# A change to a kernel

A Trainium2 kernel in raw Bass. Each change is traced through the code before it is run; then its result is given, and at the end why.

## The inputs

From the reference program:

~~~python
D_MODEL = 1024
BATCH = 1
SEQ = 256
DEPTH = 1
DEC_BATCH = 1
DEC_SEQ = 1024
PAST_LEN = 256
GRID_W = 64
ROPE_THETA = 10000.0
NORM_EPS = 1e-6
MLA_HEADS = 4
QK_NOPE = 128
QK_ROPE = 64
V_HEAD = 128
Q_LORA = 384
KV_LORA = 256
MLA_WIDTH = MLA_HEADS * V_HEAD
SSM_HEADS = 8
SSM_HEAD_DIM = 64
SSM_WIDTH = SSM_HEADS * SSM_HEAD_DIM
SSM_GROUPS = 2
D_STATE = 128
D_CONV = 3
CHUNK = 128
CONV_DIM = SSM_WIDTH + 2 * SSM_GROUPS * D_STATE
MIX_WIDTH = MLA_WIDTH + SSM_WIDTH
IN_WIDTH = Q_LORA + KV_LORA + QK_ROPE + SSM_WIDTH + CONV_DIM + 2 * SSM_HEADS
D_FF = -(-8 * D_MODEL // (3 * 256)) * 256
Q_BLOCK = 128
kernel_name = "hybrid_mla_ssd_prefix_dit_step"
_drawn_inputs = setup_inputs
def setup_inputs(seed: int = 0) -> dict:
    key = jax.random.key(seed)
    ks = iter(jax.random.split(key, 32))
    nrm = lambda shape, s=1.0: jax.random.normal(next(ks), shape, jnp.float32) * s
    gain = lambda shape: 1.0 + 0.1 * jax.random.normal(next(ks), shape, jnp.float32)
    u = jax.random.uniform(next(ks), (DEPTH, 2, SSM_HEADS), jnp.float32)
    dt0 = jnp.exp(u * (math.log(0.1) - math.log(0.001)) + math.log(0.001))
    dt_bias = dt0 + jnp.log(-jnp.expm1(-dt0))
    a_log = jnp.log(jax.random.uniform(next(ks), (DEPTH, 2, SSM_HEADS), jnp.float32, 1.0, 16.0))
    return {
        "x_prompt": nrm((BATCH, SEQ, D_MODEL)),
        "x_sample": nrm((DEC_BATCH, DEC_SEQ, D_MODEL)),
        "cache_ckv": nrm((DEC_BATCH, DEPTH, PAST_LEN, KV_LORA)),
        "cache_krope": nrm((DEC_BATCH, DEPTH, PAST_LEN, QK_ROPE)),
        "state_ssm": nrm((DEC_BATCH, DEPTH, 2, SSM_HEADS, SSM_HEAD_DIM, D_STATE), 0.1),
        "c": nrm((DEC_BATCH, D_MODEL)),
        "c_ctx": nrm((D_MODEL,)),
        "w_mod": nrm((DEPTH, D_MODEL, 6 * D_MODEL), D_MODEL ** -0.5),
        "b_mod": nrm((DEPTH, 6 * D_MODEL), 0.01),
        "g_pre_mix": gain((DEPTH, D_MODEL)),
        "g_post_mix": gain((DEPTH, D_MODEL)),
        "w_in": nrm((DEPTH, D_MODEL, IN_WIDTH), D_MODEL ** -0.5),
        "g_q": gain((DEPTH, Q_LORA)),
        "w_uq": nrm((DEPTH, Q_LORA, MLA_HEADS * (QK_NOPE + QK_ROPE)), Q_LORA ** -0.5),
        "g_kv": gain((DEPTH, KV_LORA)),
        "w_ukv": nrm((DEPTH, KV_LORA, MLA_HEADS * (QK_NOPE + V_HEAD)), KV_LORA ** -0.5),
        "conv_w": nrm((DEPTH, D_CONV, CONV_DIM), D_CONV ** -0.5),
        "conv_b": nrm((DEPTH, CONV_DIM), 0.01),
        "dt_bias": dt_bias,
        "a_log": a_log,
        "d_skip": gain((DEPTH, SSM_HEADS)),
        "g_ssm_out": gain((DEPTH, SSM_WIDTH)),
        "w_out": nrm((DEPTH, MIX_WIDTH, D_MODEL), MIX_WIDTH ** -0.5),
        "g_pre_ffn": gain((DEPTH, D_MODEL)),
        "g_post_ffn": gain((DEPTH, D_MODEL)),
        "w_gate": nrm((DEPTH, D_MODEL, D_FF), D_MODEL ** -0.5),
        "w_up": nrm((DEPTH, D_MODEL, D_FF), D_MODEL ** -0.5),
        "w_down": nrm((DEPTH, D_FF, D_MODEL), D_FF ** -0.5),
    }
def setup_inputs(seed=0):
    import zlib
    import numpy as np
    out = dict(_drawn_inputs(seed))
    spreads = {}
    factors = {'cache_ckv': 5.022,
     'cache_krope': 8.0,
     'b_mod': 3.304,
     'g_q': 8.0,
     'conv_b': 4.158,
     'd_skip': 22.349,
     'state_ssm': 53.891}
    for name, (base, spread) in spreads.items():
        noise = np.random.default_rng([zlib.crc32(name.encode()), seed]).standard_normal(out[name].shape)
        drawn = base * np.exp(spread * noise) if base else spread * noise
        out[name] = __import__('jax').numpy.asarray(drawn.astype(out[name].dtype))
    for name, factor in factors.items():
        out[name] = (out[name] * factor).astype(out[name].dtype)
    return out
~~~

## The kernel

This version passes the check below. Parts that the changes do not touch are left out, as marked.

~~~python
import itertools
from contextlib import ExitStack
import concourse.bass as bass
from concourse import mybir
P = 128
F32 = mybir.dt.float32
F32R = mybir.dt.float32r
BF16 = mybir.dt.bfloat16
ALU = mybir.AluOpType
ACT = mybir.ActivationFunctionType
AX_X = mybir.AxisListType.X
D = 1024
KD = D // P
N_LAT, N_PROMPT, N_CACHE = 1024, 256, 256
T = N_LAT + N_PROMPT
NT = T // P
NT_LAT = N_LAT // P
BLOCKS = [(0, 512), (512, 512), (1024, 256)]
# ... lines 19 to 21 left out
KQ, KKV = Q_LORA // P, KV_LORA // P
# ... lines 23 to 47 left out
class Chain:
    def __init__(self, eng, sem):
        self.eng, self.sem, self.n = eng, sem, 0
    def mark(self, ins):
        ins.then_inc(self.sem, 1)
        self.n += 1
    def wait(self, back=0):
        self.eng.wait_ge(self.sem, self.n - back)
    def link(self, ins):
        self.mark(ins)
        self.wait()
# ... lines 59 to 87 left out
class Turn:
    def __init__(self, L, xn, banks, full, hT_hi, hT_lo, scale_col, shift_col):
        self.L, self.xn, self.banks, self.full = L, xn, banks, full
        self.hi, self.lo, self.a, self.s = hT_hi, hT_lo, scale_col, shift_col
# ... lines 92 to 94 left out
    def pe(self, pe, n, normed):
        b, k = self.steps[n]
        t0, w = BLOCKS[b][0] // P, BLOCKS[b][1] // P
        if k == 0:
            pe.wait_ge(normed, t0 + w)
        if n >= 2:
            pe.wait_ge(self.modulated, n - 1)
        for i in range(w):
            mm = pe.transpose(self.banks(n)[:, i * P:(i + 1) * P], self.xn[:, t0 + i, k * P:(k + 1) * P], self.L.ident)
        mm.then_inc(self.transposed, 1)
    def act(self, act, n, scaled):
        b, k = self.steps[n]
        w, g = BLOCKS[b][1], int(BLOCKS[b][0] >= N_LAT)
        if b == 0:
            act.wait_ge(scaled, k + 1)
        act.wait_ge(self.transposed, n + 1)
        if n >= 2:
            act.wait_ge(self.h_ready, n - 1)
        act.activation(self.full[:, n % 2, :w], self.banks(n)[:, :w], ACT.Identity,
                       bias=self.s[:, k, g:g + 1], scale=self.a[:, k, g:g + 1]).then_inc(self.modulated, 1)
    def dve(self, dve, n):
        b, k = self.steps[n]
        c0, w = BLOCKS[b]
        dve.wait_ge(self.modulated, n + 1)
        dve.tensor_copy(self.hi[:, k, c0:c0 + w], self.full[:, n % 2, :w]).then_inc(self.rounded, 1)
        dve.wait_ge(self.rounded, n + 1)
        dve.tensor_tensor(self.lo[:, k, c0:c0 + w], self.full[:, n % 2, :w],
                          self.hi[:, k, c0:c0 + w].bitcast(F32), ALU.subtract).then_inc(self.h_ready, 1)
class NormStage:
    def __init__(self, L, small, xn, junk):
# ... lines 125 to 128 left out
        self.squared, self.meansq, self.rstd_ready, self.xn_ready = (
            L.sem(f"n1_{n}") for n in ("squared", "meansq", "rstd_ready", "xn_ready"))
# ... lines 131 to 133 left out
    def load(self, eng, tile, t):
        eng.dma_start(self.xn[:, t, :], tile).then_inc(self.x_loaded[self.group(t)], 16)
    def act_square(self, act, t):
        act.wait_ge(self.x_loaded[self.group(t)], 16 if t < 8 else 32)
        if t >= 1:
            act.wait_ge(self.squared, t)
        act.activation(self.junk, self.xn[:, t, :], ACT.Square, accum_out=self.ssq[:, t:t + 1]).then_inc(self.squared, 1)
# ... lines 141 to 144 left out
    def dve_mean(self, dve, t):
        dve.wait_ge(self.squared, t + 1)
        dve.tensor_scalar(self.ms[:, t:t + 1], self.ssq[:, t:t + 1], 1.0 / D, EPS, ALU.mult,
                          ALU.add).then_inc(self.meansq, 1)
    def dve_scale(self, dve, t):
        dve.wait_ge(self.rstd_ready, t + 1)
        dve.tensor_scalar(self.xn[:, t, :], self.xn[:, t, :], self.rstd[:, t:t + 1], None,
                          ALU.mult).then_inc(self.xn_ready, 1)
class FirstMod:
    QUARTER = P // 4
    def __init__(self, L, raw, banks, psC, rows):
        self.L, self.raw, self.banks, self.psC, self.rows = L, raw, banks, psC, rows
        self.loaded = [L.sem(f"m1_w_loaded{i}") for i in range(KD)]
        self.product, self.row_ready, self.turned, self.col_ready, self.scaled = (
            L.sem(f"m1_{n}") for n in ("product", "row_ready", "turned", "col_ready", "scaled"))
    def load(self, eng, k):
        half = KD // 2 * MOD_W
        for h in range(2):
            eng.dma_start(self.raw(k)[:, h, :], self.L.dram["w_mod"][k][:, h * half:(h + 1) * half]
                          ).then_inc(self.loaded[k], 16)
# ... lines 165 to 174 left out
    def act_row(self, act, k):
        act.wait_ge(self.product, k + 1)
        if k >= 2:
            act.wait_ge(self.turned, k - 1)
        act.activation(self.rows[:, k % 2, :], self.banks[k % 2][:, :MOD_W], ACT.Copy).then_inc(self.row_ready, 1)
# ... lines 180 to 187 left out
    def dve_col(self, dve, k):
        both = slice(k, k + KD + 1, KD)
        L = self.L
        dve.wait_ge(self.turned, k + 1)
        dve.tensor_tensor(L.mod[:, both, :], self.psC[:, 0:4].rearrange("p (s g) -> p s g", s=2),
                          across(L.cols[:, C_BMOD + k:C_BMOD + k + KD + 1:KD], 2), ALU.add).then_inc(self.col_ready, 1)
        dve.wait_ge(self.col_ready, k + 1)
        dve.scalar_tensor_tensor(L.scale1[:, k, :], L.mod[:, KD + k, :], 1.0,
                                 L.cols[:, C_GPRE + k:C_GPRE + k + 1].to_broadcast([P, 2]), ALU.add, ALU.mult
                                 ).then_inc(self.scaled, 1)
class ModStage:
    QUARTER = P // 4
    def __init__(self, L, st, tag, first, last, banks, depth, slots):
        self.L, self.first, self.last, self.banks, self.depth, self.slots = L, first, last, banks, depth, slots
# ... lines 202 to 216 left out
    def load(self, eng, j):
        i = j - self.first
        r = i % self.depth
        if i >= self.depth:
            eng.wait_ge(self.product, i + 1 - self.depth)
        eng.dma_start(flat(self.ring[:, r, :, :]), self.L.dram["w_mod"][j]).then_inc(self.loaded[r], 16)
# ... lines 223 to 228 left out
        for first in (0, 4):
# ... lines 230 to 253 left out
    def dve_col(self, dve, j):
        i = j - self.first
        dve.wait_ge(self.turned, i + 1)
        if self.is_gate(j):
            n = self.n_gates(j)
            if n >= 2:
                dve.wait_ge(self.row_out[n % 2], 16 * (n // 2))
            dve.tensor_copy(self.gate[:, n % 2, :], self.psC[0:2, :MOD_W]).then_inc(self.col_ready, 1)
        else:
            dve.tensor_tensor(self.L.mod[:, 2 * j:2 * j + 2, :], self.psC[:, 0:4].rearrange("p (s g) -> p s g", s=2),
                              across(self.L.cols[:, C_BMOD + 2 * j:C_BMOD + 2 * j + 2], 2),
                              ALU.add).then_inc(self.col_ready, 1)
# ... lines 266 to 270 left out
def split3(pe, out, w_hi, w_lo, x_hi, x_lo, first, last, onto=False):
    pe.matmul(out, w_hi, x_hi, start=first, stop=False, skip_group_check=onto)
    pe.matmul(out, w_hi, x_lo, start=False, stop=False, skip_group_check=onto)
    return pe.matmul(out, w_lo, x_hi, start=False, stop=last, skip_group_check=onto)
# ... lines 275 to 279 left out
def phase_front(L):
    nc = L.nc
    L.next_phase()
    with ExitStack() as st:
        raw = L.sb(st, "win_raw", [P, 2, KD, P])
        w_hi = L.sb(st, "win_hi", [P, 2, KD, P], F32R)
        w_lo = L.sb(st, "win_lo", [P, 2, KD, P], F32R)
        conv = L.sb(st, "conv_acc", [P, T])
# ... lines 288 to 290 left out
        rope_p = L.sb(st, "rope_prompt", [P, N_PROMPT])
# ... lines 292 to 298 left out
        psP = L.ps(st, "psP", [P, 2, 3, 512])
# ... lines 300 to 313 left out
        L.rows = in_hi
        L.last_mixed, L.st_out = in_hi[:, 4:8, (NT - 1) * P:NT * P], st_in
        L.table = at("rope_table", "hT_lo", 6 * T * 4, [P, T])
        L.wq_raw = at("wq_raw", "hT_lo", 7 * T * 4, [P, KQ, 256])
        L.wk_raw = at("wk_raw", "hT_lo", 7 * T * 4 + KQ * 1024, [P, KKV, P])
        L.wv_raw = at("wv_raw", "cache_in", 4096, [P, KKV, 256])
        L.early = [L.home["hT_hi"], L.home["hT_hi"] + 4 * T * 4, L.home["hT_lo"] + 6 * T * 4, L.home["hT_lo"] + 7 * T * 4,
                   L.home["hT_lo"] + 7 * T * 4 + KQ * 1024, L.home["cache_in"] + 4096]
# ... lines 322 to 326 left out
        cb = at("cb", "m2_w_hi", 14336, [P, 2, P])
        assert L.home["hT_lo"] == L.home["hT_hi"] + KD * T * 4
        staged = at("w_mod_staged", "hT_hi", 0, [P, 2, KD, T])
        L.cond_q = at("cond_q", "m2_w_lo", 0, [P, KD, P // 4])
        first_rows = at("m1_rows", "m2_row", 0, [P, 2, MOD_W])
        first = FirstMod(L, lambda k: staged[:, :, k, 0:KD // 2 * MOD_W], (mod.psM[:, 0, :], psP[:, 0, 1, :]),
                         mod.psC, first_rows)
        norm = NormStage(L, norm_small, L.xn, at("n1_junk", "cache_turned", 0, [P, D])[:])
        def turn_bank(n):
# ... lines 336 to 343 stand in the diff
         ip_consts, squares, summed, kvn_ready, qn_ready, out_copied) = (L.sem("ip_" + n) for n in (
             "win_hi", "win_lo", "used", "act_read", "dve_read", "conv_ready", "conv_read", "dve", "act", "mod_scale",
             "c_loaded", "t_loaded", "consts", "squares", "summed", "kvn_ready", "qn_ready", "out_copied"))
        kv_stored, kr_stored, q_stored, cache_stored, out_stored = (L.own_sem("ip_" + n) for n in (
            "kv_stored", "kr_stored", "q_stored", "cache_stored", "out_stored"))
        u_loaded = [L.own_sem(f"ss_u{i}") for i in range(2)]
        mix_stored, fin_out = (L.own_sem("ss_" + n) for n in ("mix_stored", "fin_out"))
        L.w_early, L.cache_in, L.kr_in = (L.own_sem("at_" + n) for n in ("w_early", "cache_in", "kr_in"))
        L.q_in, L.kv_in = ([L.own_sem(f"at_{n}_in{b}") for b in range(3)] for n in ("q", "kv"))
        L.mix_stored, L.fin_out = mix_stored, fin_out
# ... lines 354 to 363 left out
        table = L.dtT
# ... lines 365 to 370 left out
        pack = conv[:].rearrange("p (i c k) -> p i c k", i=2, c=NT)
# ... lines 372 to 376 left out
        U_PIECES = [(which, c) for which in range(2) for c in range(0, NT, 2)]
        U_AT = {("q", 1): ((0, 1), (), (2, 3)), ("q", 2): ((4, 5), (6, 7), (8, 9))}
        U_BY = {("q", 1): 4, ("q", 2): 10}
        (swapped, dt_copied, dt_turned, dt_pe, dt_act, dt_dve, fch, packed, pack_clear, u_turned, u_read) = (
            L.sem("dt_" + n) for n in ("swapped", "copied", "turned", "pe", "act", "dve", "feats", "packed", "clear",
# ... lines 382 to 389 left out
        midway = lambda m: MODS[number[m]][0:1] if number.get(m) in MIDWAY else ()
        after = lambda m: MODS.get(number.get(m), ())[len(midway(m)):]
        splits = lambda m: SPLIT_AT.get(number.get(m), ())
# ... lines 393 to 411 left out
        def columns(m):
            ct = number.get(m)
# ... lines 414 to 416 left out
        def until(eng, m):
            eng.wait_ge(used, m + 1)
        def bank(m):
            return psP[:, m % 2, :, :]
        @block.sync
        def _(sp):
            def load(ct):
                if ct >= 2:
                    sp.wait_ge(lo_ready, ct - 1)
                sp.dma_start(raw[:, ct % 2, :, :], L.dram["w_in"][ct]).then_inc(loaded[ct % 2], 16)
            def x_load(t):
# ... lines 428 to 446 stand in the diff
            sp.dma_start(cc[:], L.dram["cache_ckv"][0, 0].rearrange("(a p) n -> p a n", p=P)).then_inc(c_loaded, 16)
            for r in range(2):
                sp.dma_start(cr[:, :, r, :], L.dram["cache_krope"][0, 0].rearrange("(a p) n -> p a n", p=P)
                             ).then_inc(c_loaded, 16)
            mod.load(sp, MOD_EARLY)
            for ct in range(N_TILES + N_Z - 2):
                nxt = tiles[ct + 1] if ct + 1 < N_TILES else None
                for n in midway(nxt):
                    mod.load(sp, MOD_EARLY + n)
                load(ct + 2)
                for n in after(nxt):
                    if n >= 1:
                        mod.load(sp, MOD_EARLY + n)
# ... lines 460 to 465 left out
            for dst, name in ((L.table, "rope_table"), (L.wq_raw, "w_uq"), (L.wk_raw, "w_uk"), (L.wv_raw, "w_uv")):
                src = L.dram[name] if name == "rope_table" else L.dram[name][0]
                sp.dma_start(dst[:], src).then_inc(L.w_early, 16)
# ... lines 469 to 483 left out
        def _(pool):
            pool.memset(norm.neghalf, -0.5).then_inc(ip_consts, 1)
# ... lines 486 to 488 left out
            for t in range(NT):
                norm.pool_rstd(pool, t)
            for m, (kind, i) in enumerate(SEQUENCE):
                if kind == "kv" and i == 1:
                    until(pool, place["fold", 0])
                    pool.memset(conv[:], 0.0).then_inc(pack_clear, 1)
# ... lines 495 to 528 left out
            p.link(pool.memset(nh[:], -0.5))
# ... lines 530 to 537 left out
            def rstd(c):
                pool.wait_ge(squared, c + 1)
                p.link(pool.tensor_scalar(ms[:, c:c + 1], ss[:, c:c + 1], 1.0 / SW, EPS, ALU.mult, ALU.add))
# ... lines 541 to 562 left out
        def _(act):
            chain = Chain(act, ach)
            def split(ct):
                act.wait_ge(loaded[ct % 2], 16 * (ct // 2 + 1))
                if not for_tile(ct):
                    n = ct - N_TILES
                    act.wait_ge(mod.product, last_mod)
                    act.activation(flat(wz_hi[:, 2 * n:2 * n + 2, :]), flat(raw[:, ct % 2, :, :]), ACT.Copy
                                   ).then_inc(hi_ready, 1)
                    return
                if ct >= 2:
                    until(act, tiles[ct - 2])
                act.activation(w_hi[:, ct % 2, :, :], raw[:, ct % 2, :, :], ACT.Copy).then_inc(hi_ready, 1)
            def square(src, dst):
# ... lines 577 to 596 stand in the diff
                turn.act(act, n, first.scaled)
            act.wait_ge(ip_consts, 3)
            for m, (kind, i) in enumerate(SEQUENCE):
                for ct in splits(m):
                    split(ct)
                src = flat(bank(m))[:, 0:T]
                if kind == "rope":
                    until(act, m)
                    act.wait_ge(turn.h_ready, 24)
                    act.activation(conv[64:128, :], src[0:64, :], ACT.Copy).then_inc(swapped, 1)
                    act.activation(dt_raw[64:80, :], src[64:80, :], ACT.Copy).then_inc(dt_copied, 1)
                if kind == "xbc":
# ... lines 609 to 619 left out
                    act.activation(L.xbcT[:, i, :], conv[:], ACT.Silu,
# ... lines 621 to 625 left out
                if kind == "kv":
                    chain.link(act.activation(L.xbcT[:, 6 + i, :], src, ACT.Copy))
                    act.sem_inc(act_read, 1)
                    square(6 + i, i)
                elif kind == "q":
# ... lines 631 to 635 left out
                    chain.link(act.activation(L.xbcT[:, 3 + i, :], src, ACT.Copy))
# ... lines 637 to 640 left out
                elif kind in ("sumkv", "sumq"):
# ... lines 642 to 645 left out
                    act.activation(L.xbcT[:, 2, :], src, ACT.Sqrt, bias=eps[:],
# ... lines 647 to 649 left out
                elif kind == "cache":
                    chain.link(act.activation(flat(cst[:, 0:2, :]), bank(m)[:, 0, :], ACT.Copy))
                    chain.link(act.activation(cst[:, 2, :], bank(m)[:, 1, 0:N_CACHE], ACT.Copy))
# ... lines 653 to 658 left out
                elif kind == "fold":
                    act.activation(L.xbcT[:, 2, :], src, ACT.Copy).then_inc(act_read, 1)
# ... lines 661 to 731 left out
        def _(dve):
            chain = Chain(dve, dch)
            def split(ct):
                dve.wait_ge(hi_ready, ct + 1)
                if not for_tile(ct):
                    n = ct - N_TILES
                    dve.wait_ge(mod.product, last_mod)
                    dve.tensor_tensor(flat(wz_lo[:, 2 * n:2 * n + 2, :]), flat(raw[:, ct % 2, :, :]),
                                      flat(wz_hi[:, 2 * n:2 * n + 2, :]).bitcast(F32), ALU.subtract
                                      ).then_inc(lo_ready, 1)
                    return
                dve.tensor_tensor(w_lo[:, ct % 2, :, :], raw[:, ct % 2, :, :],
                                  w_hi[:, ct % 2, :, :].bitcast(F32), ALU.subtract).then_inc(lo_ready, 1)
# ... lines 745 to 747 left out
            def invert(m, cols=slice(0, T)):
                dve.wait_ge(act_read, reads(m, False))
                chain.link(dve.reciprocal(L.xbcT[:, 2, cols], L.xbcT[:, 2, cols]))
# ... lines 751 to 756 left out
            def decays():
                dve.wait_ge(dt_turned, 1)
                f.link(dve.tensor_tensor(v, in_dt(psD), row(L.cols[:, C_DB:C_DB + 16]), ALU.add))
# ... lines 760 to 763 left out
                f.mark(dve.scalar_tensor_tensor(cq, w, 1.0, e, ALU.subtract, ALU.subtract))
                f.link(dve.tensor_scalar(t3, w, 0.5, -1.5, ALU.mult, ALU.add))
                f.link(dve.tensor_tensor(cq, cq, t3, ALU.mult))
                dve.wait_ge(dt_act, 3)
                f.link(dve.tensor_tensor(lw, lw, cq, ALU.add))
                f.link(dve.scalar_tensor_tensor(dt, v, 0.0, lw, ALU.max, ALU.add))
                dve.scalar_tensor_tensor(da, dt, -1.0, row(rate[:]), ALU.mult, ALU.mult).then_inc(dt_dve, 1)
                dve.tensor_scalar(w, dt, 2.0 ** -60, None, ALU.max).then_inc(dt_dve, 1)
            def weights():
                dve.wait_ge(dt_pe, 2)
                tot, cum = in_dt(psD), in_dt(psE)
                f.mark(dve.tensor_tensor(u, cum, krow(K_SA), ALU.mult))
                f.link(dve.tensor_tensor(t3, da, krow(K_SB), ALU.mult))
                f.link(dve.tensor_tensor(u, u, t3, ALU.add))
                dve.wait_ge(dt_act, 5)
                f.mark(dve.tensor_tensor(eoff, tot, krow(K_MT), ALU.mult))
                f.link(dve.tensor_tensor(wgt, tot, krow(K_MD), ALU.mult))
                f.mark(dve.tensor_tensor(eoff, eoff, u, ALU.add))
                f.link(dve.tensor_tensor(wgt, wgt, u, ALU.subtract))
                dve.sem_inc(dt_dve, 1)
                f.link(dve.tensor_tensor(w, w, v, ALU.min))
                f.link(dve.tensor_tensor(up, u, w, ALU.subtract))
                dve.wait_ge(pack_clear, 1)
                for i, x in enumerate((u, up)):
                    f.link(dve.tensor_copy(rnd[:], x))
                    f.link(dve.tensor_copy(pack[:, i, :, 0:16], rnd[:].bitcast(F32)))
                    dve.tensor_tensor(pack[:, i, :, 32:48], x, rnd[:].bitcast(F32), ALU.subtract).then_inc(packed, 1)
                    dve.wait_ge(packed, i + 1)
                dve.wait_ge(dt_act, 7)
                f.link(dve.tensor_tensor(wgt, wgt, dt, ALU.mult))
                assert f.n == F_ALL
            def take_u(n):
                which, c = U_PIECES[n]
                dve.wait_ge(u_turned, n + 1)
                dst = (u2, L.up2)[which]
                dve.tensor_copy(dst[0:64, c * P:(c + 2) * P], (psD, psE)[n % 2][0:64, :]).then_inc(u_read, 1)
            dve.wait_ge(cond_ready, 1)
# ... lines 801 to 823 stand in the diff
                turn.dve(dve, n)
                if n in X_LATER:
                    norm.dve_scale(dve, X_LATER[n])
            dve.wait_ge(turn.h_ready, 24)
            for m, (kind, i) in enumerate(SEQUENCE):
                for n in splits(m)[:1]:
                    split(n)
                for n in midway(m):
                    mod.dve_col(dve, MOD_EARLY + columns(m)[0])
                    mod.dve_row(dve, MOD_EARLY + n)
                for n in splits(m)[1:]:
                    split(n)
                src = flat(bank(m))
# ... lines 837 to 847 stand in the diff
                elif kind == "cache":
                    weights()
                elif kind == "sumkv":
                    for n in U_AT["q", 1][0]:
                        take_u(n)
                    invert(m, slice(0, T // 2))
                elif kind == "q" and i >= 1:
                    if i == 1:
                        invert(m - 1, slice(T // 2, T))
                    for n in itertools.chain(*U_AT[kind, i][2 - i:]):
# ... lines 858 to 862 left out
                elif kind == "out":
                    until(dve, m)
                    dve.tensor_copy(co[:], bank(m)[:, 0, :].rearrange("p (a n) -> p a n", a=2)).then_inc(out_copied, 1)
                    dve.tensor_copy(ko[:], bank(m)[:, 1, 0:256].rearrange("p (a n) -> p a n", a=2)[:, :, 0:ROPE]
# ... lines 867 to 869 left out
                elif kind == "xbc":
# ... lines 871 to 877 left out
                    chain.link(dve.tensor_scalar(conv[:], src[:, 0:T], tap[1], None, ALU.mult))
                    for a, b in ((0, N_LAT), (N_LAT, T)):
                        chain.mark(dve.scalar_tensor_tensor(conv[:, a + 1:b], src[:, a:b - 1], tap[0],
                                                            conv[:, a + 1:b], ALU.mult, ALU.add))
                    chain.wait()
                    for a, b in ((0, N_LAT), (N_LAT, T)):
                        chain.mark(dve.scalar_tensor_tensor(conv[:, a:b - 1], src[:, a + 1:b], tap[2],
                                                            conv[:, a:b - 1], ALU.mult, ALU.add))
                    chain.wait()
# ... lines 887 to 890 left out
                for n in columns(m)[-1:]:
                    mod.dve_col(dve, MOD_EARLY + n)
# ... lines 893 to 906 left out
            f.link(dve.tensor_copy(sf[:, 0, :], A[3]))
            dve.wait_ge(z_done, 1)
            f.link(dve.tensor_copy(sb_in(down[0]), quads(A[2])))
# ... lines 910 to 913 left out
            for i, c in enumerate(steps):
# ... lines 915 to 919 left out
                if c == NT - 1:
                    dve.wait_ge(z_done, NT - 1)
                    f.link(dve.memset(sb_in(c), 0.0))
                f.link(dve.tensor_tensor(heads4(quads(tmp[:])), heads4(sb_in(c)), per_head(cdrow[:, c, 8:16]), ALU.mult))
# ... lines 924 to 926 left out
                f.link(dve.tensor_tensor(dst, quads(tmp[:]), quads(swept(i)), ALU.add))
                dve.sem_inc(s_ready, 1)
            def weights_in_chunk(c):
# ... lines 930 to 933 left out
                f.link(dve.tensor_tensor(w, seg[:, 0:SH, :], seg[:, SH:2 * SH, :], ALU.add))
# ... lines 935 to 937 left out
            def next_state(c):
                dve.wait_ge(s_mm, NS + c + 1)
                if c == NT_LAT - 1:
                    f.link(dve.memset(sf[:, 1 - c % 2, :], 0.0))
                else:
                    dve.wait_ge(dec_ready, c + 1 - (c >= NT_LAT))
                    dst = fin[:, 0, :] if c == NT - 1 else sf[:, 1 - c % 2, :]
                    f.link(dve.tensor_tensor(dst, decayed[:], A[1], ALU.add))
                dve.sem_inc(sf_ready, 1)
            weights_in_chunk(0)
            for c in range(NT):
# ... lines 949 to 957 left out
                f.link(dve.tensor_tensor(yv[:, c % 2, :], yv[:, c % 2, :], off_b[:], ALU.add))
# ... lines 959 to 962 left out
                f.link(dve.tensor_tensor(yv[:, c % 2, :], yv[:, c % 2, :], A[3], ALU.add))
# ... lines 964 to 969 left out
        def _(pe):
            def turn_u(n):
                which, c = U_PIECES[n]
                pe.wait_ge(packed, which + 1)
                pe.wait_ge(dt_dve, 5)
                if n >= 2:
                    pe.wait_ge(u_read, n - 1)
                for j in range(2):
                    mm = pe.transpose((psD, psE)[n % 2][0:64, j * P:(j + 1) * P], pack[:, which, c + j, :], L.ident)
                mm.then_inc(u_turned, 1)
            def mod_step(n):
# ... lines 981 to 1018 stand in the diff
                if m < 2:
                    continue
                dve = by_dve(SEQUENCE[m - 2])
                pe.wait_ge(dve_read if dve else act_read, reads(m - 2, dve))
                out = bank(m)
                ct = number.get(m)
                if kind == "fold":
                    pe.wait_ge(t_loaded, 32)
                    pe.wait_ge(dt_copied, 1)
# ... lines 1028 to 1031 left out
                    for b, (c0, w) in enumerate(BLOCKS):
                        mm = pe.matmul(out[:, b, :w], fold_in[:], conv[:, c0:c0 + w], start=True, stop=True)
                elif kind == "cache":
# ... lines 1035 to 1041 left out
                    mm.then_inc(used, 1)
# ... lines 1043 to 1050 left out
                elif kind in ("sumkv", "sumq"):
                    pe.wait_ge(ip_consts, 3)
                    pe.wait_ge(summed, 1 if kind == "sumkv" else 3)
                    for b, (c0, w) in enumerate(BLOCKS):
                        mm = pe.matmul(out[:, b, :w], L.ones[:], L.xbcT[:, 0, c0:c0 + w], start=True, stop=True)
                elif kind == "out":
                    pe.wait_ge(kvn_ready, 2)
                    pe.wait_ge(dve_read, 1)
                    for a in range(2):
                        for k in range(2):
                            pe.transpose(out[:, 0, (2 * a + k) * P:(2 * a + k + 1) * P],
                                         L.xbcT[:, 6 + k, N_LAT + a * P:N_LAT + (a + 1) * P], L.ident)
                    for a in range(2):
                        mm = pe.transpose(out[:, 1, a * P:(a + 1) * P], rope_p[:, a * P:(a + 1) * P], L.ident)
                else:
                    s = ct % 2
                    pe.wait_ge(lo_ready, ct + 1)
                    for b, (c0, w) in enumerate(BLOCKS):
                        for k in range(KD):
                            if k == (2 if (kind, i, b) == ("q", 2, 0) else 0):
# ... lines 1071 to 1073 left out
                                for n in U_AT.get((kind, i), ((), (), ()))[b]:
# ... lines 1075 to 1078 left out
                            mm = split3(pe, out[:, b, :w], w_hi[:, s, k, :], w_lo[:, s, k, :],
                                        L.hT_hi[:, k, c0:c0 + w], L.hT_lo[:, k, c0:c0 + w], k == 0, k == KD - 1)
                if kind != "cache":
                    mm.then_inc(used, 1)
# ... lines 1083 to 1100 left out
            def z_tile(i):
                c = down[i]
                if i == 0:
                    pe.wait_ge(lo_ready, N_TILES + N_Z)
# ... lines 1105 to 1109 left out
                for k in range(KD):
                    if k == KD // 2 and i >= 1:
                        turn_x(i - 1)
                    mm = split3(pe, Q[:, 3 - i % 2, :], L.hT_hi[:, k, chunk(c)], L.hT_lo[:, k, chunk(c)], wz_hi[:, k, :],
# ... lines 1114 to 1216 left out
class OutProj:
# ... lines 1218 to 1220 left out
    def __init__(self, L):
        self.L = L
        at = lambda name, skip, shape, dt=F32: L.nc.alloc_sbuf_tensor_at(name, shape, dt, offset=L.o_v + skip)
        self.first, self.second = at("wo_first", 20480, [P, 11, D], F32R), at("wo_second", 71680, [P, 5, D], F32R)
# ... lines 1225 to 1228 left out
        self.hi, self.lo, self.mixS_loaded, self.mix_hi, self.mix_lo = (
            L.own_sem("op_" + n) for n in ("w_hi", "w_lo", "s0_loaded", "m0_hi", "m0_lo"))
# ... lines 1231 to 1236 left out
    def load(self, eng, k):
        n = self.ORDER.index(k)
        eng.dma_start(self.raw(k), self.L.dram["w_out"][k * P:(k + 1) * P, :]
                      ).then_inc(self.ring_loaded[n % 3] if n < self.AHEAD else self.extra_loaded, 16)
# ... lines 1241 to 1247 left out
        act.activation(self.part(k, 0), self.raw(k), ACT.Copy, scale=gain).then_inc(self.hi, 1)
# ... lines 1249 to 1261 left out
def phase_attention(L):
# ... lines 1263 to 1265 left out
    with ExitStack() as st:
# ... lines 1267 to 1279 left out
        (wl, wvl, w_hi_r, w_split, proj, drained, hi_done, score, m_ready, nm_ready, e_ready,
         pt_done, pth_ready, ptl_ready, pv, o_read, dch) = (L.sem("at_" + n) for n in (
             "wl", "wvl", "w_hi", "w_split", "proj", "drained", "hi_done", "score", "m_ready",
             "nm_ready", "e_ready", "pt_done", "pth_ready", "ptl_ready", "pv", "o_read", "dch"))
        S = flat(psS[:])
# ... lines 1285 to 1305 left out
        def pieces(u):
            t, base = units[u][1], T * (u % 2)
            if t >= NT_LAT:
                return [(base, N_LAT, N_PROMPT)]
# ... lines 1310 to 1319 left out
        RING = [3, 4, 1, 0, 2]
# ... lines 1321 to 1332 left out
        def operand(kind, b):
            c0, w = stage[kind][b]
            if kind == "v":
                return v_hi[:, c0:c0 + 2, :, :], v_lo[:, c0:c0 + 2, :, :], 512
            if kind == "fold":
                return qr[:, c0:c0 + w], qr[64:128, c0:c0 + w], w
            hi, lo = (kn_hi, kn_lo) if kind == "k" else (q_hi, q_lo)
            return hi[:, c0:c0 + w], lo[:, c0:c0 + w], w
        @block.sync
        def _(sp):
# ... lines 1343 to 1360 left out
            for n in (0, 1, 2, 6, 7):
                wo.load(sp, wo.ORDER[n])
            sp.dma_start(flat(wo.mixS0[:]), L.mixS[0]).then_inc(wo.mixS_loaded, 16)
            for n in (3, 4, 5):
                sp.wait_ge(wo.lo, n - 2)
                wo.load(sp, wo.ORDER[n])
        @block.scalar
        def _(act):
            def split(h):
                act.wait_ge(wl, 32 * h)
                act.wait_ge(proj, n_proj(h))
                act.activation(wq_hi[:], wq_raw[:], ACT.Copy).then_inc(w_hi_r, 1)
                act.activation(wk_hi[:], wk_raw[:], ACT.Copy).then_inc(w_hi_r, 1)
                if h % 2 == 0:
                    act.wait_ge(wvl, 16 * (h // 2))
                    act.activation(wv_hi[:], wv_raw[:], ACT.Copy).then_inc(w_hi_r, 1)
            def high(h, kind):
                for b, n, i in of_kind(h, kind):
                    hi, _, w = operand(kind, b)
                    src = psS[:, RING[i % 5], :w]
                    act.wait_ge(proj, n + 1)
                    if kind == "v":
                        src = src.rearrange("p (a h v) -> p a h v", a=2, h=2)
                    act.activation(hi, src, ACT.Copy).then_inc(hi_done, 1)
# ... lines 1385 to 1404 left out
            for src, hi, _, sem, n in landed:
                act.wait_ge(sem, n)
                act.activation(hi, src, ACT.Copy).then_inc(in_hi, 1)
# ... lines 1408 to 1410 left out
            for h in range(HEADS):
                for t in range(NT):
# ... lines 1413 to 1426 left out
                    else:
# ... lines 1428 to 1432 left out
                        if t == 6 and h + 1 < HEADS:
                            split(h + 1)
# ... lines 1435 to 1448 left out
                if h == HEADS - 1:
# ... lines 1450 to 1452 left out
                    for src, hi, _ in wo.first_mixes():
                        act.activation(hi, src, ACT.Copy).then_inc(wo.mix_hi, 1)
# ... lines 1455 to 1462 left out
        def _(dve):
            c = Chain(dve, dch)
            def split(h):
                dve.wait_ge(w_hi_r, 2 * h - 1 + (h + 1) // 2)
                c.mark(dve.tensor_tensor(wq_lo[:], wq_raw[:], wq_hi[:].bitcast(F32), ALU.subtract))
                c.mark(dve.tensor_tensor(wk_lo[:], wk_raw[:], wk_hi[:].bitcast(F32), ALU.subtract))
                if h % 2 == 0:
                    dve.wait_ge(w_hi_r, 2 * h + h // 2)
                    c.mark(dve.tensor_tensor(wv_lo[:], wv_raw[:], wv_hi[:].bitcast(F32), ALU.subtract))
                c.wait()
                dve.sem_inc(w_split, 1)
            def rotate(h):
                for b, n, i in of_kind(h, "qrope"):
                    c0, w = BLOCKS[b]
# ... lines 1477 to 1479 left out
            def low(h, kind):
                for b, n, i in of_kind(h, kind):
                    hi, lo, w = operand(kind, b)
                    src = psS[:, RING[i % 5], :w]
                    dve.wait_ge(hi_done, high_index(h, i) + 1)
                    if kind == "v":
                        src = src.rearrange("p (a h v) -> p a h v", a=2, h=2)
                    if kind == "fold":
                        src, hi = src[64:128, :], lo
                    dve.tensor_tensor(lo, src, hi.bitcast(F32), ALU.subtract).then_inc(drained, 1)
# ... lines 1490 to 1511 left out
            def split_in(first, last):
                for i in range(first, last):
                    src, hi, lo = landed[i][:3]
                    dve.wait_ge(in_hi, i + 1)
                    dve.tensor_tensor(lo, src, hi.bitcast(F32), ALU.subtract).then_inc(in_lo, 1)
# ... lines 1517 to 1522 left out
            for h in range(HEADS):
# ... lines 1524 to 1560 left out
                if h == HEADS - 1:
                    for n, (src, hi, lo) in enumerate(wo.first_mixes()):
                        dve.wait_ge(wo.mix_hi, n + 1)
                        dve.tensor_tensor(lo, src, hi.bitcast(F32), ALU.subtract).then_inc(wo.mix_lo, 1)
# ... lines 1565 to 1572 left out
        def _(pe):
            def project(h, kind, only=None):
                for b, n, i in of_kind(h, kind):
# ... lines 1576 to 1587 left out
                    c0, w = stage[kind][b]
                    bank = psS[:, RING[i % 5], :]
# ... lines 1590 to 1598 left out
                    else:
                        w_hi, w_lo, x_hi, x_lo, kn = ((wk_hi, wk_lo, L.ckv_hi, L.ckv_lo, KKV) if kind == "k" else
# ... lines 1601 to 1608 left out
            def scores(u, piece):
                t = units[u][1]
                last = piece == len(pieces(u)) - 1
                late = last and not (len(pieces(u)) == 1 and u % 2 == 0)
# ... lines 1613 to 1621 left out
                if u % NT >= 1 + (not late):
                    pe.wait_ge(e_ready, u - 1 + late)
# ... lines 1624 to 1714 left out
def phase_mix_ffn(L):
# ... lines 1716 to 1790 left out
    with ExitStack() as st:
# ... lines 1792 to 1817 left out
        (h_hi, h_lo, w_hi, w_lo, t1_made, t2_made, t3_made, t4_made, dprod, ev_a, ev_d, v_made, c_done) = (
            L.sem("dn_" + n) for n in ("h_hi", "h_lo", "w_hi", "w_lo", "t1_made", "t2_made", "t3_made", "t4_made",
# ... lines 1820 to 1904 left out
        def _(sp):
# ... lines 1906 to 1966 left out
            def load_d(e):
# ... lines 1968 to 1972 left out
                if e >= HR:
                    sp.wait_ge(h_lo, e - HR + 1)
                    sp.wait_ge(w_lo, e - HR + 1)
# ... lines 1976 to 1990 left out
            def load_row(i):
                c = slice(5 * D, 6 * D)
                src = (L.gate_rows[0:1, c], L.gate_rows[1:2, c], L.dram["b_mod"][:, c], L.dram["g_post_ffn"])[i]
                dst = rows[:, i, :] if i < 2 else out[:, i - 2, :]
                sp.dma_start(dst, src.to_broadcast([P, D])).then_inc(row_loaded, 16)
# ... lines 1996 to 2026 left out
        def _(act):
# ... lines 2028 to 2115 left out
            def highs(e):
# ... lines 2117 to 2129 left out
                act.activation(ring_w(e, 0), d_block(s)[:, f, :], ACT.Copy).then_inc(w_hi, 1)
# ... lines 2131 to 2202 left out
            def square_a(t):
                u, late = t % HT, t >= HT
# ... lines 2205 to 2209 left out
            def square_b(t):
                u, late = t % HT, t >= HT
                act.wait_ge(v_made, HT + u + 1) if late else act.wait_ge(c_done, t + 1)
# ... lines 2213 to 2237 left out
        def _(dve):
# ... lines 2239 to 2310 left out
            def add_c(dst, src, bank, c, added):
                dve.tensor_tensor(dst[:, chunk(c)], src[:, chunk(c)], bank(c), ALU.add).then_inc(added, 1)
# ... lines 2313 to 2341 left out
            def pair_sum(m, i):
                a, b = (2 * m) % 3, (2 * m + 1) % 3
                if i == 0:
# ... lines 2345 to 2350 left out
                    ins = dve.tensor_tensor(hs[0], g2[a], g2[b], ALU.add)
                elif i == 1:
                    dve.wait_ge(hs_made, 4 * m + 1)
                    ins = dve.tensor_tensor(hs[1], hs[0], g1[a], ALU.subtract)
                elif i == 2:
                    ins = dve.tensor_tensor(hs[2], g1[a], g2[a], ALU.subtract)
                else:
                    dve.wait_ge(hs_made, 4 * m + 2)
                    ins = dve.tensor_tensor(hs[3], g1[b], hs[1], ALU.subtract)
                ins.then_inc(hs_made, 1)
            def lows(e):
# ... lines 2362 to 2365 left out
                dve.wait_ge(w_hi, e + 1)
                dve.tensor_tensor(ring_w(e, 1), d_block(s)[:, f, :], ring_w(e, 0).bitcast(F32), ALU.subtract
                                  ).then_inc(w_lo, 1)
# ... lines 2369 to 2463 left out
            def weight_sum(s, f):
# ... lines 2465 to 2467 left out
                elif s == 3:
                    dve.wait_ge(t1_made, f + 1)
                    dve.tensor_tensor(b12[:, f, :], b22[:, f, :], b12[:, f, :], ALU.subtract).then_inc(t3_made, 1)
                    dve.wait_ge(w_lo, 3 * FH + f + 1)
# ... lines 2472 to 2475 left out
            def add(s, u):
                bank = d_bank(HT * s + u)
                dve.wait_ge(dprod, tile_done(s, u))
                if s == 1:
                    dve.wait_ge(ev_a, u + 1)
                    dve.tensor_tensor(acc_d[:, u, :], acc_a[:, u, :], bank, ALU.add).then_inc(ev_d, 1)
                elif s == 6:
# ... lines 2483 to 2485 left out
                    dve.tensor_tensor(acc_a[:, u, :], acc_a[:, u, :], bank, ALU.add).then_inc(c_done, 1)
                else:
                    if s == 5:
                        dve.wait_ge(v_made, u + 1)
                    dve.tensor_tensor(acc_a[:, u, :], acc_a[:, u, :], bank, ALU.add).then_inc(ev_d, 1)
# ... lines 2491 to 2514 left out
            scaled = []
            def by_row(t, i):
                u, late, g = t % HT, t >= HT, int(t >= NT_LAT)
# ... lines 2518 to 2527 left out
            def finish(t):
                dve.wait_ge(rs_r, t + 1)
                dve.wait_ge(fi_yt, max(i + 1 for i, x in enumerate(scaled) if x == t))
# ... lines 2531 to 2568 left out
        def _(pe):
            def turn(t):
# ... lines 2571 to 2683 left out
            for e in range(NE - LATE):
                s, f = divmod(e, FH)
                pe.wait_ge(h_lo, e + 1)
                pe.wait_ge(w_lo, e + 1)
# ... lines 2688 to 2691 left out
            for u in range(HT):
                for e in range(NE - LATE, NE):
                    if u == 0:
                        pe.wait_ge(h_lo, e + 1)
                        pe.wait_ge(w_lo, e + 1)
                    mm = down(e, u, FH - 1)
                mm.then_inc(dprod, 1)
def hybrid_layer_kernel(nc, dram, outs):
    with ExitStack() as stack:
        L = Layer(nc, dram, outs)
        sb = L.sb
        L.const = sb(stack, "const", [P, N_CONST])
        L.ident = L.const[:, K_ID:K_ID + P]
        L.fold = L.const[:, K_FOLD:K_FOLD + P]
        L.cols = sb(stack, "cols", [P, N_COLS])
        L.mod = sb(stack, "mod", [P, 6 * KD, 2])
        L.scale1, L.scale2 = (sb(stack, f"scale{i}", [P, KD, 2]) for i in (1, 2))
        L.y1 = nc.dram_tensor("y1_scratch", (NT, P, D), F32, kind="Internal").ap()
        L.mixS = nc.dram_tensor("ssm_mix_scratch", (NT, P, SW), F32, kind="Internal").ap()
        L.u_s = nc.dram_tensor("u_scratch", (2, 16, T), F32, kind="Internal").ap()
        L.q_s = nc.dram_tensor("q_scratch", (KQ, P, T), F32, kind="Internal").ap()
        L.kv_s = nc.dram_tensor("kv_scratch", (KKV, P, NKEY), F32, kind="Internal").ap()
        L.kr_s = nc.dram_tensor("kr_scratch", (P, NKEY), F32, kind="Internal").ap()
        L.hv = nc.dram_tensor("hid_variants", (7, FH, P, TH), F32, kind="Internal").ap()
        L.gate_rows = nc.dram_tensor("gate_rows", (2, 6 * D), F32, kind="Internal").ap()
# ... lines 2717 to 2754 left out
def shape_constants(np):
# ... lines 2756 to 2773 left out
    table = np.zeros((P, T), np.float32)
# ... lines 2775 to 2782 left out
def kernel(**inputs):
# ... lines 2784 to 2787 left out
    const, table = shape_constants(np)
# ... lines 2789 to 2835 left out
    for name, v in dram_arrays.items():
        arrays[f"in_{name}"] = np.ascontiguousarray(v)
        dram[name] = nc.dram_tensor(f"in_{name}", v.shape, F32, kind="ExternalInput").ap()
# ... lines 2839 to 2842 left out
~~~

## The check

Each version is built for the chip and then run in the instruction-level simulator with its race detector on. The run must end, and the outputs must be finite and agree with the reference within bounds. A version can fail by a data race, a semaphore race, a deadlock, NaN or inf, wrong values, a read of memory that it has not written, or a refusal by the build. The simulator fills memory that was never written with NaN and refuses most reads of bytes that still belong to an earlier tile.

## Change 1, to the kernel above

~~~diff
--- before.py
+++ after.py
@@ -336,8 +336,9 @@
             return (psP[:, 0, 2, :], psP[:, 1, 2, :])[n % 2] if n < 2 * KD else (mod.psM[:, 0, :], mod.psC[:])[n % 2]
         turn = Turn(L, L.xn, turn_bank, conv[:, 0:1024].rearrange("p (a n) -> p a n", a=2), L.hT_hi, L.hT_lo, L.scale1,
                     L.mod[:, 0:KD, :])
-        X_IN = {4: 4, 5: 5, 6: 6, 7: 7}
-        X_LATER = {8: 8, 9: 9}
+        X_LATER = {9: 8, 10: 9}
+        LAG = 5
+        BESIDE = {13: (8,), 14: (9,), 15: (10,), 18: (11,)}
         cond_loaded, const_loaded, cond_ready = (L.sem(n) for n in ("cond_loaded", "const_loaded", "cond_ready"))
         loaded = [L.sem(f"win_loaded{i}") for i in range(2)]
         (hi_ready, lo_ready, used, act_read, dve_read, conv_ready, conv_read, dch, ach, mod_done, c_loaded, t_loaded,
@@ -428,19 +429,17 @@
                 norm.load(sp, L.dram["x_sample"][t * P:(t + 1) * P, :] if t < NT_LAT else
                           L.dram["x_prompt"][(t - NT_LAT) * P:(t - NT_LAT + 1) * P, :], t)
             sp.dma_start(cond[:], L.dram["cond"]).then_inc(cond_loaded, 16)
-            first.load(sp, 0)
             sp.dma_start(L.cols[:], L.dram["cols"]).then_inc(const_loaded, 16)
             sp.dma_start(L.const[:], L.dram["const"]).then_inc(const_loaded, 16)
             for t in range(4):
                 x_load(t)
-            for k in range(1, KD):
+            for k in range(KD):
                 first.load(sp, k)
-                if k == 1:
+                if k == 0:
                     load(0)
+                elif k == 2:
                     load(1)
-                if k in X_IN:
-                    x_load(X_IN[k])
-            for t in range(8, NT):
+            for t in range(4, NT):
                 x_load(t)
             sp.dma_start(table[:], L.dram["rope_table_in"]).then_inc(t_loaded, 16)
             sp.dma_start(fold_in[:], L.dram["fold_in"]).then_inc(t_loaded, 16)
@@ -577,20 +576,19 @@
                 act.activation(L.xbcT[:, dst, :], L.xbcT[:, src, :], ACT.Square).then_inc(squares, 1)
             act.wait_ge(cond_loaded, 16)
             act.activation(scond[:], cond[:], ACT.Silu).then_inc(cond_ready, 1)
-            first.act_row(act, 0)
             for t in range(4):
                 norm.act_square(act, t)
-            turn.act(act, 0, first.scaled)
-            first.act_row(act, 1)
-            split(0)
-            for k in range(2, KD + 1):
-                turn.act(act, k - 1, first.scaled)
+            for k in range(KD):
+                first.act_row(act, k)
+                if k == 0:
+                    split(0)
+                elif k == KD - 1:
+                    norm.act_square(act, 4)
+                turn.act(act, k, first.scaled)
                 if k == 2:
                     split(1)
-                if k < KD:
-                    first.act_row(act, k)
-                if k in X_IN:
-                    norm.act_square(act, X_IN[k])
+            for t in range(5, 8):
+                norm.act_square(act, t)
             for n in range(KD, 3 * KD):
                 if n in X_LATER:
                     norm.act_square(act, X_LATER[n])
@@ -801,23 +799,24 @@
             dve.tensor_copy(L.cond_q[:].rearrange("p k (g r) -> p (k g) r", g=2), across(scond[:], P // 8)
                             ).then_inc(cond_ready, 1)
             norm.dve_mean(dve, 0)
-            dve.wait_ge(const_loaded, 32)
-            first.dve_col(dve, 0)
             for t in range(1, 4):
                 norm.dve_mean(dve, t)
                 norm.dve_scale(dve, t - 1)
             norm.dve_scale(dve, 3)
-            turn.dve(dve, 0)
-            split(0)
-            for k in range(2, KD + 1):
-                first.dve_col(dve, k - 1)
-                turn.dve(dve, k - 1)
+            dve.wait_ge(const_loaded, 32)
+            for k in range(KD):
+                first.dve_col(dve, k)
+                if k == 0:
+                    split(0)
+                elif k == KD - 1:
+                    norm.dve_mean(dve, 4)
+                turn.dve(dve, k)
                 if k == 2:
                     split(1)
-                if k - 1 in X_IN:
-                    norm.dve_scale(dve, X_IN[k - 1])
-                if k in X_IN:
-                    norm.dve_mean(dve, X_IN[k])
+            for t in range(5, 8):
+                norm.dve_scale(dve, t - 1)
+                norm.dve_mean(dve, t)
+            norm.dve_scale(dve, 7)
             for n in range(KD, 3 * KD):
                 if n in X_LATER:
                     norm.dve_mean(dve, X_LATER[n])
@@ -837,11 +836,11 @@
                 if kind == "rope":
                     dve.wait_ge(t_loaded, 32)
                     until(dve, m)
-                    dve.wait_ge(swapped, 1)
-                    dve.wait_ge(dt_copied, 1)
                     chain.mark(dve.tensor_copy(rope_p[:], src[:, N_LAT:T]))
                     chain.mark(dve.tensor_tensor(conv[0:64, :], src[0:64, 0:T], table[0:64, :], ALU.mult))
+                    dve.wait_ge(swapped, 1)
                     chain.link(dve.tensor_tensor(conv[64:128, :], conv[64:128, :], table[64:128, :], ALU.mult))
+                    dve.wait_ge(dt_copied, 1)
                     dve.sem_inc(dve_read, 1)
                 elif kind == "fold":
                     decays()
@@ -981,38 +980,53 @@
                 if n >= 1:
                     mod.pe_turn(pe, MOD_EARLY + n - 1)
                 mod.pe_product(pe, MOD_EARLY + n)
-            def first_tiles(n, which):
+            def first_tile(m, n):
                 b, k = turn.steps[n]
                 c0, w = BLOCKS[b]
                 pe.wait_ge(turn.h_ready, n + 1)
                 if n == 0:
-                    pe.wait_ge(lo_ready, which[-1] + 1)
+                    pe.wait_ge(lo_ready, m + 1)
                 if n == KD:
                     pe.wait_ge(first.row_ready, KD)
                 if n == 2 * KD:
                     pe.wait_ge(turn.modulated, 2 * KD)
-                for m in which:
-                    mm = split3(pe, bank(m)[:, b, :w], w_hi[:, m, k, :], w_lo[:, m, k, :], L.hT_hi[:, k, c0:c0 + w],
-                                L.hT_lo[:, k, c0:c0 + w], k == 0, k == KD - 1)
-                    if n == 3 * KD - 1:
-                        mm.then_inc(used, 1)
+                mm = split3(pe, bank(m)[:, b, :w], w_hi[:, m, k, :], w_lo[:, m, k, :], L.hT_hi[:, k, c0:c0 + w],
+                            L.hT_lo[:, k, c0:c0 + w], k == 0, k == KD - 1)
+                if n == 3 * KD - 1:
+                    mm.then_inc(used, 1)
             pe.wait_ge(cond_ready, 2)
             first.pe_product(pe, 0)
             pe.wait_ge(const_loaded, 32)
+            turn.pe(pe, 0, norm.xn_ready)
             first.pe_turn(pe, 0)
-            turn.pe(pe, 0, norm.xn_ready)
+            turn.pe(pe, 1, norm.xn_ready)
             for k in range(1, KD):
                 first.pe_product(pe, k)
-                turn.pe(pe, k, norm.xn_ready)
                 if k >= 2:
-                    first_tiles(k - 2, (0, 1))
+                    turn.pe(pe, k, norm.xn_ready)
+                    first_tile(0, k - 2)
+                if k >= LAG:
+                    first_tile(1, k - LAG)
                 first.pe_turn(pe, k)
-            for n in range(KD, 3 * KD + 2):
+            first_tile(0, KD - 2)
+            first_tile(1, KD - LAG)
+            first_tile(1, KD - LAG + 1)
+            first_tile(0, KD - 1)
+            first_tile(1, KD - LAG + 2)
+            turn.pe(pe, KD, norm.xn_ready)
+            first_tile(1, KD - LAG + 3)
+            turn.pe(pe, KD + 1, norm.xn_ready)
+            first_tile(1, KD - LAG + 4)
+            for n in range(KD + 2, 3 * KD + 2):
                 if n == 2 * KD:
                     pe.wait_ge(first.col_ready, KD)
                 if n < 3 * KD:
                     turn.pe(pe, n, norm.xn_ready)
-                first_tiles(n - 2, (0, 1))
+                first_tile(0, n - 2)
+                for late in BESIDE.get(n, ()):
+                    first_tile(1, late)
+            for n in range(KD + 4, 3 * KD):
+                first_tile(1, n)
             pe.wait_ge(turn.modulated, 3 * KD)
             mod_step(0)
             for m, (kind, i) in enumerate(SEQUENCE):
~~~

### Trace

1. The diff, hunk by hunk.
- Hunk 1: `X_IN` goes; `X_LATER` becomes {9: 8, 10: 9}; `LAG`, `BESIDE` are new.
- Hunk 2 (SP): x tiles 0-3 load first, then `first.load` 0-7 with `load(0)`, `load(1)`, then x tiles 4-9. Touches `x_loaded`, `loaded`.
- Hunk 3 (ACT): new order of `act_row`, `split`, `turn.act`, `act_square`.
- Hunk 4 (DVE): new order of `dve_col`, `split`, `turn.dve`, `dve_mean`, `dve_scale`.
- Hunk 5 (DVE, "rope"): the `swapped` and `dt_copied` waits move below two reads of `src` = `bank(m)` in PSUM.
- Hunk 6 (PE): `first_tiles` becomes `first_tile(m, n)`, tile 1 lags tile 0. Touches the `psP` banks, `used`, `lo_ready`, `hT_hi`/`hT_lo`.

2. Hunk 2, semaphores. `act_square` waits `x_loaded[group(t)]` for 16 if t < 8, else 32. `group` is left out. Tiles 4-7 now load back to back; the printed counts are unchanged. `load(0)` and `load(1)` use separate `loaded[ct % 2]` and have no wait for ct < 2. SP blocks on nothing new.

3. Can the opening deadlock? `first.pe_product` and `pe_turn` are left out; the printed waits name `product`, `row_ready`, `turned`.
- PE: product 0, `turn.pe(0)` waits `xn_ready` ≥ 4. DVE gives that after `dve_scale(3)`, fed by ACT squares 0-3, which precede `act_row(0)`. Met.
- `pe_turn(0)` follows `act_row(0)`, which needs `product` 1. Met.
- ACT k=0: `turn.act(0)` waits `scaled` 1 (`dve_col(0)`, after `turned` 1) and `transposed` 1. Met.
- k=1: `act_row(1)` needs product 1, issued after `turn.pe(1)`, which has no wait. `pe_turn(1)` then feeds `dve_col(1)`.
- k=2: PE `turn.pe(2)` waits `modulated` 1; `first_tile(0, 0)` waits `h_ready` 1 and `lo_ready` 1, both given at DVE k=0.
- k=5: `first_tile(1, 0)` waits `lo_ready` 2; `split(1)` sits at k=2 on ACT and DVE.
- k=7: ACT `act_square(4)`, DVE `dve_mean(4)` after `dve_col(7)`; `turn.act(7)` needs `scaled` 8 and `h_ready` 6. Met.
No cycle among these.

4. Norm counts. `squared` order on ACT: 0-3, 4, 5-7, then 8 and 9 at n=9, 10: ascending. DVE scales 0-3, then 4, 5, 6 in the loop, 7, then 8, 9. `turn.pe(8)` needs `xn_ready` 8, given before `turn.dve(8)`; `turn.pe(16)` needs 10, given after `turn.dve(10)`. The counts index tiles correctly.

5. Coverage of `first_tile`. Tile 0: n = 0..5 in the k loop, 6, 7, then n−2 for n = 10..25, so 8..23. Tile 1: 0, 1, 2 in the loop, 3, 4, 5, 6, 7, `BESIDE` 8-11, then 12..23. Each block starts at k=0 and ascends. `used` rises for tile 0, then tile 1: still two increments in order. Interleaved groups sit in different banks, `psP[:, 0, b]` and `psP[:, 1, b]`.

6. Borrowed banks. `psP[:, 0, 1, :]` holds odd products; `first_tile(0, 8)` waits `row_ready` ≥ 8 before overwriting it. `psP[:, m, 2, :]` serves turns below 16; `first_tile(m, 16)` waits `modulated` ≥ 16 for both m. `turn.pe(1)` writes `psP[:, 1, 2]` while nothing else holds it. Closed by those waits.

7. `staged` aliases `hT_hi` and `hT_lo`: slot k, columns below `KD // 2 * MOD_W`. `turn.dve(k)` overwrites slot k after `modulated` k+1, which follows `act_row(k)` on ACT with its wait `product` ≥ k+1. Product k has finished reading by then.

8. Hunk 5. The "rope" entry's index: `first_tile` fills banks 0 and 1 for m < 2, and `BESIDE` delays tile 1; `SEQUENCE` is left out, so m is not fixed. Both engines read `src = flat(bank(m))` after `until(m)`.
ACT: `until(act, m)`, `wait_ge(turn.h_ready, 24)`, then
`act.activation(conv[64:128, :], src[0:64, :], ACT.Copy).then_inc(swapped, 1)` reads partitions 0-63, columns 0..1279, banks 0-2 of the group;
`act.activation(dt_raw[64:80, :], src[64:80, :], ...)` reads quadrant 2 of the same banks.
DVE after the change: `wait_ge(t_loaded, 32)`, `until(dve, m)`, then
`dve.tensor_copy(rope_p[:], src[:, N_LAT:T])` reads all 128 partitions, columns 1024..1279, bank 2;
`dve.tensor_tensor(conv[0:64, :], src[0:64, 0:T], table[0:64, :], ...)` reads partitions 0-63 of banks 0-2.

9. Is anything left between ACT's reads and DVE's? Before, `swapped` and `dt_copied` stood ahead of both DVE reads. Now DVE's earlier waits are `h_ready` 24 (its own), `hi_ready` through `splits(m)`, and the `mod` waits of `midway(m)`. ACT runs `split(ct)` for `splits(m)` before its rope copies, so `hi_ready` for those orders nothing after them. `midway` waits concern `mod.turned` from PE, `row_out` for gate columns, and a `dve_row` that is left out. In the other direction ACT waits only `used` and `h_ready` 24, both ahead of DVE's reads. So both engines are released by the same `used` increment and read the same bank × quadrant: bank 2, quadrants 0-1 for the `rope_p` copy against the swap copy; banks 0-2, quadrants 0-1 for the product; quadrant 2 of bank 2 against the `dt_raw` copy.

10. Does read against read count? The Trainium skill, "PSUM — Partial Sum Buffer", states that two different engines on one bank and quadrant at once raise a collision error, a ScalarE read with a VectorE read included, whichever columns they touch, and that colliding readers mostly get wrong data. The pair of step 9 is exactly that case and no semaphore separates it.

11. The rest of hunk 5. `conv[64:128]` is read by DVE after `swapped`, so the SBUF hand-over holds. DVE's write of `conv[0:64]` follows its own `h_ready` 24, after the last use of `turn.full`. `dve_read` still rises after `dt_copied`, so PE's reuse of the bank stays ordered behind ACT's reads.

12. Weighing. Steps 3-7 close on printed waits; deadlock is not found, though `pe_product`, `pe_turn` and `group` are unseen. Step 9 finds unordered ScalarE and VectorE reads of the same PSUM banks and quadrants, absent of any ordering on every schedule. The forecast is a PSUM bank conflict reported by the race detector at the "rope" stage. The remaining chance of a pass lies in the detector treating two reads as harmless.

Verdict before the run: it fails with a data race (chance of passing: 27 in 100).

### Result

The version failed with a data race.

~~~text
PsumBankConflict: PSUM bank conflict (core 0): Activation READ(psP) and the earlier DVE READ(psP) both use PSUM bank 2, partitions 0-31, and nothing orders them: the earlier instruction is DVE instruction #89 and engine Activation is only synchronized with DVE instructions through #87.
Prior Instruction I-1067 : DVE TensorTensor out=[dt.float32@conv_acc_set:[[1280, 64], [1, 1280]]] in=[dt.float32@psP_set:[[3072, 64], [1, 1280]], dt.float32@dtT_set:[[1280, 64], [1, 1280]]] op=AluOpType.mult  update:S[ip_dve]++1
Current Instruction I-568 : ACT Activation wait:S[n1_h_ready]>=24 out=[dt.float32@conv_acc_set+81920:[[1280, 64], [1, 1280]]] in=[dt.float32@psP_set:[[3072, 64], [1, 1280]], 0, 1, 0] func=ActivationFunctionType.Copy  update:S[dt_swapped]++1
~~~

## Trying a fix

Step 9 found this: the message pairs the `swapped` copy, I-568, with DVE #89, I-1067, on bank 2, partitions 0-31; Activation knows DVE only through #87. Both PSUM reads need ordering: `swapped` before the product, `dt_copied` before the all-partition `rope_p` copy.

~~~diff
--- before.py
+++ after.py
@@ -837,9 +837,9 @@
                     dve.wait_ge(t_loaded, 32)
                     until(dve, m)
-                    chain.mark(dve.tensor_copy(rope_p[:], src[:, N_LAT:T]))
+                    dve.wait_ge(swapped, 1)
                     chain.mark(dve.tensor_tensor(conv[0:64, :], src[0:64, 0:T], table[0:64, :], ALU.mult))
-                    dve.wait_ge(swapped, 1)
-                    chain.link(dve.tensor_tensor(conv[64:128, :], conv[64:128, :], table[64:128, :], ALU.mult))
+                    chain.mark(dve.tensor_tensor(conv[64:128, :], conv[64:128, :], table[64:128, :], ALU.mult))
                     dve.wait_ge(dt_copied, 1)
+                    chain.link(dve.tensor_copy(rope_p[:], src[:, N_LAT:T]))
                     dve.sem_inc(dve_read, 1)
                 elif kind == "fold":
~~~

After `swapped`, the product reads quadrants 0-1 while the `dt_raw` copy can only be in quadrant 2. After `dt_copied`, ACT has left the bank and `rope_p` may read all partitions. The chain still counts three increments, and its final wait precedes `dve_read`. ACT waits on none of the moved DVE work, so no cycle arises. The risks are a detector coarser than quadrants and a fault in the reordered front that this one hid. Chance of passing: 86 in 100.

The patched version passed the check.

The run confirms that the two waits, placed ahead of the reads they guard, satisfy the check; the patched version was not run on a chip. The patch cures the fault by real ordering. It gives up the overlap of the product with the swap copy and of the `rope_p` copy with both ACT copies, and keeps both products free of `dt_copied`. The forecast's "ACT waits on none of the moved DVE work" guesses at left-out lines. No hunk was tested alone.

## Why change 1 failed

The Trainium skill, "PSUM — Partial Sum Buffer", decides the case: two different engines on one bank × quadrant at once collide, a read against a read included, while different quadrants of one bank do not. Before the change, `swapped` and `dt_copied` stood ahead of both DVE reads of `src`. A chip would be harmed if the reads overlap: that page reports status 1004 and mostly wrong read data (not run on a chip).

The trace in hindsight. Steps 9 and 10 decided it and hold. The bank numbers of step 9 count within `bank(m)` and were not tied to physical banks. The result settles the doubt of step 12: the detector counts two reads as a conflict. The other pairs of step 9, the `rope_p` copy against both ACT copies, are not in the message; the patched version orders them behind `swapped` and `dt_copied`. Steps 2, 3 and 7 rested on left-out lines (`group`, `pe_product`, `pe_turn`, `MOD_W`), step 9 on `dve_row` and `SEQUENCE`. The patched version keeps the other hunks and passes, so together they raise nothing in the simulator.

To carry over. When a change moves a wait below a PSUM read, list every other engine's access to the same bank × quadrant, reads included, and check that a semaphore still orders each pair. A shared wait on the producing matmul orders both readers behind TensorE but not against each other.
